# A change to a kernel

A Trainium2 kernel in raw Bass. Each change is traced through the code before it is run; then its result is given, and at the end why.

## The inputs

From the reference program:

~~~python
D_MODEL = 1024
BATCH = 1
SEQ = 1024
DEPTH = 1
CHUNK = 64
PLE_DIM = 256
RET_HEADS = 4
RET_QK_DIM = 64
RET_V_DIM = 128
RET_ROT_BASE = 10000.0
ATT_Q_HEADS = 8
ATT_KV_HEADS = 2
ATT_HEAD_DIM = 64
WINDOW = 128
WINDOW_CHUNKS = WINDOW // CHUNK
ROPE_THETA = 500000.0
ROPE_DIM = ATT_HEAD_DIM // 4
D_FF = 2816
CONV_WIDTH = 3
LN_EPS = 1e-5
RMS_EPS = 1e-6
NEG_INF = -1e30
ALPHA = (2.0 * DEPTH) ** 0.25
BETA = (8.0 * DEPTH) ** -0.25
RET_Q_W = RET_HEADS * RET_QK_DIM
RET_V_W = RET_HEADS * RET_V_DIM
ATT_Q_W = ATT_Q_HEADS * ATT_HEAD_DIM
ATT_KV_W = ATT_KV_HEADS * ATT_HEAD_DIM
IN_WIDTHS = (RET_Q_W, RET_Q_W, RET_V_W, RET_V_W, ATT_Q_W, ATT_KV_W, ATT_KV_W)
IN_SCALES = (1.0, 1.0, BETA, 1.0, 1.0, 1.0, BETA)
IN_SPLITS = tuple(int(s) for s in np.cumsum(IN_WIDTHS)[:-1])
IN_COLS = sum(IN_WIDTHS)
MIX_WIDTH = RET_V_W + ATT_Q_W
kernel_name = "hybrid_retention_swa_sink_layer"
_drawn_inputs = setup_inputs
def setup_inputs(seed: int = 0) -> dict:
    key = jax.random.key(seed)
    ks = jax.random.split(key, 16)
    def nrm(k, shape, scale):
        return jax.random.normal(k, shape, jnp.float32) * scale
    x = nrm(ks[0], (BATCH, SEQ, D_MODEL), 1.0)
    p = nrm(ks[1], (DEPTH, BATCH, SEQ, PLE_DIM), 1.0)
    positions = (jax.random.randint(ks[2], (BATCH, 1), 0, 4096, jnp.int32)
                 + jnp.arange(SEQ, dtype=jnp.int32)[None, :])
    col_scale = jnp.concatenate([jnp.full((w,), s, jnp.float32) for w, s in zip(IN_WIDTHS, IN_SCALES)])
    w_in = nrm(ks[3], (DEPTH, D_MODEL, IN_COLS), D_MODEL ** -0.5) * col_scale
    w_out = nrm(ks[4], (DEPTH, MIX_WIDTH, D_MODEL), MIX_WIDTH ** -0.5 * BETA)
    attn_sinks = nrm(ks[5], (DEPTH, ATT_Q_HEADS), 0.5)
    ln1_g = 1.0 + nrm(ks[6], (DEPTH, D_MODEL), 0.02)
    ln1_b = nrm(ks[7], (DEPTH, D_MODEL), 0.02)
    w_up = nrm(ks[8], (DEPTH, D_MODEL, 2 * D_FF), D_MODEL ** -0.5)
    conv_w = nrm(ks[9], (DEPTH, CONV_WIDTH, 2 * D_FF), CONV_WIDTH ** -0.5)
    conv_b = nrm(ks[10], (DEPTH, 2 * D_FF), 0.02)
    w_down = nrm(ks[11], (DEPTH, D_FF, D_MODEL), D_FF ** -0.5 * BETA)
    ln2_g = 1.0 + nrm(ks[12], (DEPTH, D_MODEL), 0.02)
    ln2_b = nrm(ks[13], (DEPTH, D_MODEL), 0.02)
    w_ple_gate = nrm(ks[14], (DEPTH, D_MODEL, D_MODEL), D_MODEL ** -0.5)
    w_ple_proj = nrm(ks[15], (DEPTH, PLE_DIM, D_MODEL), PLE_DIM ** -0.5)
    return {"x": x, "p": p, "positions": positions, "w_in": w_in, "w_out": w_out,
            "attn_sinks": attn_sinks, "ln1_g": ln1_g, "ln1_b": ln1_b, "w_up": w_up,
            "conv_w": conv_w, "conv_b": conv_b, "w_down": w_down, "ln2_g": ln2_g,
            "ln2_b": ln2_b, "w_ple_gate": w_ple_gate, "w_ple_proj": w_ple_proj}
def setup_inputs(seed=0):
    import zlib
    import numpy as np
    out = dict(_drawn_inputs(seed))
    spreads = {}
    factors = {'attn_sinks': 8.0,
     'ln1_g': 2.9,
     'ln1_b': 3.079,
     'conv_b': 7.234,
     'ln2_g': 3.214,
     'ln2_b': 3.055}
    for name, (base, spread) in spreads.items():
        noise = np.random.default_rng([zlib.crc32(name.encode()), seed]).standard_normal(out[name].shape)
        drawn = base * np.exp(spread * noise) if base else spread * noise
        out[name] = __import__('jax').numpy.asarray(drawn.astype(out[name].dtype))
    for name, factor in factors.items():
        out[name] = (out[name] * factor).astype(out[name].dtype)
    return out
~~~

## The kernel

This version passes the check below. Parts that the changes do not touch are left out, as marked.

~~~python
import numpy as np
import concourse.bass as bass
from concourse import mybir
from contextlib import ExitStack
P = 128
TOKENS = 1024
MODEL = 1024
NT = TOKENS // P
NK = MODEL // P
CHUNK = 64
RET_HEADS, RET_QK, RET_V = 4, 64, 128
Q_HEADS, KV_HEADS, HEAD = 8, 2, 64
PLE = 256
FF = 2816
NF = FF // P
PAIRS = NF // 2
# ... lines 17 to 21 left out
W = 512
# ... lines 23 to 26 left out
C_QDEC = C_IDENT + P
C_KDEC = C_QDEC + RET_HEADS
C_SDEC = C_KDEC + RET_HEADS
C_FREQ = C_SDEC + 2
C_MHALF = C_FREQ + NFREQ
# ... lines 32 to 37 stand in the diff
    ALU, ACT, AX = mybir.AluOpType, mybir.ActivationFunctionType, mybir.AxisListType
    ctx = ExitStack()
    with ctx:
        base = nc.sbuf_base + (-nc.sbuf_base) % 64
        def at(name, offset, shape, dt=fp32):
            return nc.alloc_sbuf_tensor_at(name, [P] + list(shape), dt, offset=base + offset)
        KB = 1024
        actT_hi = at("actT_hi", 0, [NK, TOKENS], f32r)
        actT_lo = at("actT_lo", 32 * KB, [NK, TOKENS], f32r)
        RES = 64 * KB
        xT_raw = at("xT_raw", RES, [NK, TOKENS])
        rqk = at("rqk", RES, [NT, 512])
        rvy = at("rvy", RES + 16 * KB, [NT, 512])
        res = at("res", RES, [2, NT, W])
        RNG = 96 * KB
        ring_hi = at("ring_hi", RNG, [RING, W], f32r)
        ring_lo = at("ring_lo", RNG + 24 * KB, [RING, W], f32r)
        down_hi = at("down_hi", RNG, [2, MODEL], f32r)
        down_lo = at("down_lo", RNG + 24 * KB, [2, MODEL], f32r)
        gT_hi = at("gT_hi", RNG + 8 * KB, [2, TOKENS], f32r)
        gT_lo = at("gT_lo", RNG + 32 * KB, [2, TOKENS], f32r)
        up1_hi = at("up1_hi", RNG + 16 * KB, [NK, 256], f32r)
        up1_lo = at("up1_lo", RNG + 40 * KB, [NK, 256], f32r)
        pT_hi = at("pT_hi", RNG, [2, TOKENS], f32r)
        pT_lo = at("pT_lo", RNG + 24 * KB, [2, TOKENS], f32r)
        ple_hi = at("ple_hi", RNG + 8 * KB, [2, MODEL], f32r)
        ple_lo = at("ple_lo", RNG + 32 * KB, [2, MODEL], f32r)
        gw1_hi = at("gw1_hi", RNG + 16 * KB, [4, W], f32r)
        gw1_lo = at("gw1_lo", RNG + 40 * KB, [4, W], f32r)
        RAW = 144 * KB
        w_raw = at("w_raw", RAW, [RAWS, W])
        conv_ab = at("conv_ab", RAW, [2, TOKENS])
        pT_raw = at("pT_raw", RAW, [2, TOKENS])
        sig = at("sig", RAW, [2, W])
        outs = at("outs", RAW + 4 * KB, [2, W])
# ... lines 73 to 79 left out
        MIX = M
# ... lines 81 to 103 left out
        aq = mix("aq", [2, 512])
# ... lines 105 to 109 left out
        gate_raw = at("gate_raw", MIX, [8, W])
        gw0_hi = at("gw0_hi", MIX + 16 * KB, [4, W], f32r)
        gw0_lo = at("gw0_lo", MIX + 24 * KB, [4, W], f32r)
        ple_raw = at("ple_raw", MIX + 32 * KB, [2, MODEL])
# ... lines 114 to 118 left out
        minus_half = cst[:, C_MHALF:C_END]
# ... lines 120 to 134 left out
        vare = small[:, 144:152]
        rstd = small[:, 152:160]
        nbias = small[:, 160:168]
        rsum = small[:, 168:176].rearrange("p (s h) -> p s h", s=2)
        psum = [ctx.enter_context(nc.psum_tensor(f"pair{j}", [P, 2 * W], fp32)) for j in range(4)]
        def bank(b):
            return psum[b // 2][:, (b % 2) * W:(b % 2 + 1) * W]
        def sem(name):
            return ctx.enter_context(nc.semaphore(name))
# ... lines 144 to 150 left out
        gate_in = [sem(f"gate_in{j}") for j in range(8)]
# ... lines 152 to 166 left out
        aqT, aqT_out, a_score, a_max, a_exp, a_prob, a_pT, a_pT_out, a_y = (
            sem(n) for n in ("aqT", "aqT_out", "a_score", "a_max", "a_exp", "a_prob", "a_pT", "a_pT_out", "a_y"))
        a_hi, a_lo, m_T, m_hi, m_lo = (sem(n) for n in ("a_hi", "a_lo", "m_T", "m_hi", "m_lo"))
        n_var, n_rstd, n_bias, n_z, n_gain, n_h, n_T, n_hi, n_lo, n_alpha = (
            sem(n) for n in ("n_var", "n_rstd", "n_bias", "n_z", "n_gain", "n_h", "n_T", "n_hi", "n_lo", "n_alpha"))
        up_hi_s, up_lo_s, dn_hi_s, dn_lo_s = (sem(n) for n in ("up_hi", "up_lo", "dn_hi", "dn_lo"))
        u_done, c_init, c_done, gelu_s, g_mul, g_hi, g_lo, d_done, d_added = (
            sem(n) for n in ("u_done", "c_init", "c_done", "gelu", "g_mul", "g_hi", "g_lo", "d_done", "d_added"))
        gw_hi, gw_lo, gw_used, pl_hi, pl_lo, pl_done, gt_done, sig_s, gt_mul, gt_add = (
            sem(n) for n in ("gw_hi", "gw_lo", "gw_used", "pl_hi", "pl_lo", "pl_done", "gt_done", "sig",
                             "gt_mul", "gt_add"))
        def f32(ap):
            return ap.bitcast(fp32)
        items = [(b, k) for b in BLOCKS for k in range(NK)]
        first_unit = {b: j * NT for j, b in enumerate(BLOCKS)}
        N_ACT_UNITS = 5 * NT
        OUT0, OUT1 = first_unit["out0"], first_unit["out1"]
        def tok(t, n=P):
            return slice(t * P, t * P + n)
        up_hi_t, up_lo_t = (up0_hi, up1_hi), (up0_lo, up1_lo)
        gw_hi_t, gw_lo_t = (gw0_hi, gw1_hi), (gw0_lo, gw1_lo)
        block = ctx.enter_context(nc.Block())
        @block.sync
        def _(sp):
            def weight(n):
                b, k = items[n]
                c = COLS[b]
                if n >= RAWS:
                    sp.wait_ge(w_lo, n - RAWS + 1)
# ... lines 196 to 200 left out
                sp.dma_start(w_raw[:, n % RAWS, 0:c], src).then_inc(w_in_s[n % RAWS], 16)
            def residual(u):
                if u >= 2:
                    sp.wait_ge(res_done, u - 1)
                else:
                    sp.wait_ge(r_gated, NT)
                sp.dma_start(stage[:, u % 2, :], x[tok(u % NT), (u // NT) * W:(u // NT + 1) * W])\
                    .then_inc(xres_in[u % 2], 16)
            for k in range(NK):
                sp.dma_start(xT_raw[:, k, :], xT[k * P:(k + 1) * P, :]).then_inc(xT_in[k], 16)
                weight(k)
                if k == 2:
                    sp.dma_start(cst[:, :], cst_in).then_inc(cst_in_s, 16)
                    sp.dma_start(posi.bitcast(mybir.dt.int32), pos).then_inc(pos_in_s, 16)
                    sp.dma_start(sink, sinks).then_inc(pos_in_s, 16)
                    sp.dma_start(convp[:, :, :], conv).then_inc(conv_in_s, 16)
# ... lines 217 to 226 left out
            sp.wait_ge(a_lo, NT)
            for j in range(2):
                sp.dma_start(gains[:, j, :, :], ln[j].partition_broadcast(P)).then_inc(gains_in, 16)
            residual(NT)
            residual(NT + 1)
            for f in range(2):
                sp.dma_start(up_raw[:, f, :], ff_up[f]).then_inc(up_in[f], 16)
            for u in range(NT + 2, 2 * NT):
                residual(u)
            sp.wait_ge(res_done, 2 * NT)
            for f in range(2):
                sp.dma_start(down_raw[:, f, :], ff_down[f]).then_inc(down_in[f], 16)
            sp.wait_ge(n_h, NT)
            for j in range(2):
                sp.dma_start(gains[:, j, :, :], ln[2 + j].partition_broadcast(P)).then_inc(gains_in, 16)
            with sp.Fori(1, PAIRS) as i:
                for f in range(2):
                    sp.wait_ge(up_lo_s, i * 2 + (f - 1))
                    sp.dma_start(up_raw[:, f, :], ff_up[bass.ds(i * 2 + f, 1), :, :].rearrange("o p n -> (o p) n")).then_inc(up_in[f], 16)
                for f in range(2):
                    sp.wait_ge(dn_lo_s, i * 2 + (f - 1))
                    sp.dma_start(down_raw[:, f, :], ff_down[bass.ds(i * 2 + f, 1), :, :].rearrange("o p n -> (o p) n")).then_inc(down_in[f], 16)
            sp.wait_ge(up_lo_s, 2 * PAIRS)
            for k in range(NK):
                sp.dma_start(gate_raw[:, k, :], w_gate[k * P:(k + 1) * P, 0:W]).then_inc(gate_in[k], 16)
            sp.wait_ge(dn_lo_s, 2 * PAIRS)
            for k in range(2):
                sp.dma_start(ple_raw[:, k, :], w_ple[k * P:(k + 1) * P, :]).then_inc(ple_in, 16)
            sp.wait_ge(g_lo, 2 * PAIRS)
            for k in range(2):
                sp.dma_start(pT_raw[:, k, :], pT[k * P:(k + 1) * P, :]).then_inc(ple_in, 16)
            for k in range(NK):
                sp.wait_ge(gw_lo, k + 1)
                sp.dma_start(gate_raw[:, k, :], w_gate[k * P:(k + 1) * P, W:2 * W]).then_inc(gate_in[k], 16)
            for u in range(2 * NT):
                h, t = divmod(u, NT)
                sp.wait_ge(gt_add, u + 1)
                sp.dma_start(out[tok(t), h * W:(h + 1) * W], outs[:, u % 2, :]).then_inc(out_s[u % 2], 16)
            for j in range(2):
                sp.wait_ge(out_s[j], 16 * NT)
        @block.tensor
        def _(pe):
            mm = nc.tensor.matmul
            def three(dst, a_h, a_l, b_h, b_l, first, last):
                mm(dst, a_h, b_h, start=first, stop=False)
                mm(dst, a_h, b_l, start=False, stop=False)
                return mm(dst, a_l, b_h, start=False, stop=last)
            def product(u, k, dst, n):
# ... lines 275 to 281 stand in the diff
                elif u - 2 < N_ACT_UNITS:
                    pe.wait_ge(taken, u - 1)
                else:
                    pe.wait_ge(res_done, u - 2 - OUT0 + 1)
                for k in range(NK):
# ... lines 287 to 292 stand in the diff
                last.then_inc(dense, 1)
            for k in range(NK):
                pe.wait_ge(x_lo, k + 1)
                pe.wait_ge(w_lo, k + 1)
                for t in range(NT):
                    last = product(t, k, bank(t), k)
# ... lines 299 to 302 left out
            for b in ("v", "akv"):
                for t in range(NT):
                    unit(first_unit[b] + t)
            def transpose(dst, src):
                return nc.tensor.transpose(dst, src, ident)
# ... lines 308 to 314 left out
            def ak_transpose(t):
# ... lines 316 to 318 left out
                transpose(bank(3)[:, 0:P], akv[:, t, 0:P]).then_inc(akT, 1)
# ... lines 320 to 347 left out
            def aq_transpose(t):
                pe.wait_ge(arotq_s, t + 1)
                if t:
                    pe.wait_ge(m_lo, t)
                for c in range(4):
                    last = transpose(bank(2)[:, tok(c)], aq[:, t % 2, tok(c)])
                last.then_inc(aqT, 1)
            def att_scores(t):
# ... lines 356 to 361 left out
                for e in range(2):
                    n = 2 * t + e
                    dst = bank(4 + e).rearrange("p (c g k) -> p c g k", c=2, g=KV_HEADS)
# ... lines 365 to 384 left out
            def att_output(t):
# ... lines 386 to 389 left out
                for e in range(2):
                    pt = probsT[:, e, :, :].rearrange("p (c g) q -> p c g q", c=2)
                    for g in range(KV_HEADS):
                        v = akv[:, t, P + g * HEAD:P + (g + 1) * HEAD] if e else \
                            v_even[:, t, g * HEAD:(g + 1) * HEAD]
                        last = mm(bank(3)[g * HEAD:(g + 1) * HEAD, e * 256:(e + 1) * 256], v, pt[:, :, g, :],
                                  start=True, stop=True)
                last.then_inc(a_y, 1)
            def mix_transpose(t):
                pe.wait_ge(r_gated, t + 1)
                pe.wait_ge(aqT_out, t + 1)
                for h in range(RET_HEADS):
                    last = transpose(bank(2)[:, tok(h)], rvy[:, t, tok(h)])
                last.then_inc(m_T, 1)
            for t in range(NT):
                ret_transpose(t)
                ak_transpose(t)
                unit(first_unit["gate"] + t)
                ret_scores(t)
# ... lines 409 to 420 stand in the diff
                    att_output(s - 3)
                if 1 <= s <= NT:
                    mix_transpose(s - 1)
                if 2 <= s <= NT + 1:
# ... lines 425 to 427 left out
            for t in range(3, NT):
                pe.wait_ge(m_lo, t + 1)
                pe.wait_ge(a_lo, t + 1)
                unit(OUT0 + t)
            def norm_transpose(n):
                t, pair = n % NT, psum[2 + n % 2]
                pe.wait_ge(n_h, n + 1)
                if n >= 2:
                    pe.wait_ge(n_lo, n - 1)
                elif n == 0:
                    pe.wait_ge(a_exp, 2 * NT)
                else:
                    pe.wait_ge(a_pT_out, 2 * NT)
                for k in range(NK):
                    last = transpose(pair[:, tok(k)], res[:, k // 4, t, tok(k % 4)])
                last.then_inc(n_T, 1)
# ... lines 444 to 447 left out
            def up_half(f, part, half):
                w_h, w_l = up_hi_t[f], up_lo_t[f]
                dst = psum[part][:, half * W:(half + 1) * W]
                cols, toks = slice(part * P, (part + 1) * P), slice(half * W, (half + 1) * W)
# ... lines 452 to 455 left out
            def up(f, i):
                pe.wait_ge(up_lo_s, i * 2 + (f + 1))
                for part in range(2):
                    pe.wait_ge(c_done, i * 4 + (2 * f + part - 1))
                    for half in range(2):
                        last = up_half(f, part, half)
                    last.then_inc(u_done, 1)
            pe.wait_ge(up_lo_s, 1)
            pe.wait_ge(n_lo, 4)
            pe.wait_ge(res_done, 2 * NT)
            up_half(0, 0, 0)
            norm_transpose(NT - 2)
            up_half(0, 1, 0)
            norm_transpose(NT - 1)
            pe.wait_ge(n_lo, NT)
            up_half(0, 0, 1).then_inc(u_done, 1)
            up_half(0, 1, 1).then_inc(u_done, 1)
            pe.wait_ge(up_lo_s, 2)
            for part in range(2):
                pe.wait_ge(c_done, part + 1)
# ... lines 476 to 494 stand in the diff
            with pe.Fori(2, PAIRS) as i:
# ... lines 496 to 530 stand in the diff
            def copy(dst, src):
                return A(dst, src, ACT.Copy)
            def used(n):
                b, k = divmod(n, NK)
# ... lines 535 to 538 left out
            def weight_hi(n):
# ... lines 540 to 543 left out
                copy(ring_hi[:, n % RING, 0:c], w_raw[:, n % RAWS, 0:c]).then_inc(w_hi, 1)
# ... lines 545 to 548 left out
            def take(u, dst, func=ACT.Copy):
                act.wait_ge(dense, u + 1)
                c = COLS[items[u][0]]
                A(dst, bank(u if u < NT else u % 2)[:, 0:c], func).then_inc(taken, 1)
            for k in range(NK):
                act.wait_ge(xT_in[k], 16)
                copy(actT_hi[:, k, :], xT_raw[:, k, :]).then_inc(x_hi, 1)
# ... lines 556 to 561 left out
            A(trig[:, 1, :, :], trig[:, 1, :, :], ACT.Sin).then_inc(sine_s, 1)
            A(trig[:, 0, :, :], trig[:, 0, :, :], ACT.Sin, scale=0.5).then_inc(sine_s, 1)
# ... lines 564 to 583 left out
            def ret_out(t):
# ... lines 585 to 588 left out
                A(square[:, :], bank(7), ACT.Square).then_inc(r_sq, 1)
# ... lines 590 to 597 left out
            def aq_transposed(t):
                act.wait_ge(aqT, t + 1)
                act.wait_ge(a_score, 2 * t) if t else act.wait_ge(r_ms, NT)
                copy(qT_att[:, :, :, :].rearrange("p e c i -> p c e i"),
                     bank(2).rearrange("p (c e i) -> p c e i", c=4, e=2)).then_inc(aqT_out, 1)
# ... lines 603 to 608 left out
            def mix_hi(t):
                act.wait_ge(m_T, t + 1)
                copy(actT_hi[:, 0:4, tok(t)], bank(2).rearrange("p (h q) -> p h q", h=4)).then_inc(m_hi, 1)
            def probs_transposed(t):
                for e in range(2):
# ... lines 614 to 616 left out
                    copy(probsT[:, e, :, :], bank(6 + e)).then_inc(a_pT_out, 1)
            def exps(t):
                for e in range(2):
# ... lines 620 to 626 left out
                    dst = bank(4 + e).rearrange("p (b k) -> p b k", b=4)
                    for b in range(4):
                        A(probs[:, e, b, 0:keys], dst[:, b, 0:keys], ACT.Exp, bias=sneg[:, e, b:b + 1],
                          scale=HEAD ** -0.5, accum_out=ssum[:, e, b:b + 1])
                    A(sinke[:, e, :], sinkd[:, e, :], ACT.Exp).then_inc(a_exp, 1)
            for s in range(NT + 3):
# ... lines 633 to 640 stand in the diff
                    next_weights(5, s - NT)
                if s == 0:
                    ret_out(NT - 1)
                if s >= 3:
# ... lines 645 to 653 left out
            def norm_z(n):
                t = n % NT
                act.wait_ge(n_bias, n + 1)
                r = res[:, :, t, :]
                A(r, r, ACT.Identity, bias=nbias[:, t:t + 1], scale=rstd[:, t:t + 1]).then_inc(n_z, 1)
            def norm_hi(n):
                act.wait_ge(n_T, n + 1)
                copy(actT_hi[:, :, tok(n % NT)], psum[2 + n % 2][:, :].rearrange("p (k q) -> p k q", k=NK))\
                    .then_inc(n_hi, 1)
            def residual_scaled(n):
                r = res[:, :, n % NT, :]
                A(r, r, ACT.Copy, scale=ALPHA).then_inc(n_alpha, 1)
            def up_split_hi(f, i):
                act.wait_ge(up_in[f], i * 16 + 16)
                act.wait_ge(u_done, i * 4 + (2 * f - 2)) if not isinstance(i, int) or i else None
                copy(up_hi_t[f][:, :, :], up_raw[:, f, :].rearrange("p (k n) -> p k n", k=NK)).then_inc(up_hi_s, 1)
            for t in range(NT + 1):
                if t:
                    norm_z(t - 1)
                if t >= 2 and t < NT:
                    norm_hi(t - 2)
# ... lines 675 to 680 left out
            for n in (NT - 2, NT - 1):
                norm_hi(n)
                residual_scaled(n)
            def conv_first(f, i):
                for part in range(2):
                    act.wait_ge(u_done, i * 4 + (2 * f + part + 1))
                    if not (isinstance(i, int) and i == 0 and f == 0):
                        act.wait_ge(g_lo, i * 2 + f)
                    par = convp[:, bass.ds(i * 2 + f, 1), part * 4:part * 4 + 4].rearrange("p o n -> p (o n)")
                    A(conv_ab[:, part, :], psum[part][:, :], ACT.Identity, scale=par[:, 2:3], bias=par[:, 3:4])\
                        .then_inc(c_init, 1)
            def gelu(f, i):
                act.wait_ge(c_done, i * 4 + (2 * f + 1))
                A(conv_ab[:, 0, :], conv_ab[:, 0, :], ACT.Gelu_apprx_tanh).then_inc(gelu_s, 1)
            def gated_hi(f, i):
                act.wait_ge(g_mul, i * 2 + (f + 1))
                if not (isinstance(i, int) and i == 0):
                    act.wait_ge(d_done, i * NT)
                copy(gT_hi[:, f, :], conv_ab[:, 0, :]).then_inc(g_hi, 1)
# ... lines 700 to 705 stand in the diff
                if not last:
                    up_split_hi(0, i + 1)
# ... lines 708 to 747 stand in the diff
                act.wait_ge(gt_done, u + 1)
                if u >= 2:
                    act.wait_ge(gt_mul, u - 1)
                else:
                    act.wait_ge(pl_lo, 4)
                A(sig[:, u % 2, :], bank(u % 2), ACT.Sigmoid).then_inc(sig_s, 1)
        @block.vector
        def _(dve):
# ... lines 756 to 760 left out
            def settle():
                n = steps["n"]
                dve.wait_ge(dve_s, n if steps["loop"] is None else steps["loop"] + n)
            def subtract_lo(dst, src, hi):
                return V.tensor_tensor(dst, src, f32(hi), ALU.subtract)
# ... lines 766 to 774 left out
            for k in range(NK):
                dve.wait_ge(x_hi, k + 1)
                subtract_lo(actT_lo[:, k, :], xT_raw[:, k, :], actT_hi[:, k, :]).then_inc(x_lo, 1)
# ... lines 778 to 862 left out
            for t in range(NT):
# ... lines 864 to 886 left out
                if t < NT - 1:
                    dve.wait_ge(r_kv, t + 1)
                    for p in range(2):
                        dst, kv = state[:, (t + 1) % 2, p, :], bank(6)[:, p * 256:(p + 1) * 256]
# ... lines 891 to 929 left out
            for s in range(NT + 3):
# ... lines 931 to 945 left out
                if s >= 3:
                    t = s - 3
                    dve.wait_ge(a_hi, t + 1)
                    for e in range(2):
                        cols = slice(t * P + e * CHUNK, t * P + (e + 1) * CHUNK)
# ... lines 951 to 954 left out
                if 1 <= s <= NT:
                    t = s - 1
                    dve.wait_ge(m_hi, t + 1)
                    subtract_lo(actT_lo[:, 0:4, tok(t)], bank(2).rearrange("p (h q) -> p h q", h=4),
                                actT_hi[:, 0:4, tok(t)]).then_inc(m_lo, 1)
# ... lines 960 to 964 left out
            def norm_stats(n):
                t, s = n % NT, n % 2
                for h in range(2):
                    own(V.bn_stats(bnst[:, s, 6 * h:6 * h + 6], res[:, h, t, :]))
                settle()
                own(V.bn_aggr(mean[:, t, :], bnst[:, s, :]))
                settle()
                V.tensor_scalar(vare[:, t:t + 1], mean[:, t, 1:2], LN_EPS, None, ALU.add).then_inc(n_var, 1)
            def norm_bias(n):
                t = n % NT
                dve.wait_ge(n_rstd, n + 1)
                V.tensor_scalar(nbias[:, t:t + 1], mean[:, t, 0:1], rstd[:, t:t + 1], -1.0, ALU.mult, ALU.mult)\
                    .then_inc(n_bias, 1)
            def norm_gain(n):
                dve.wait_ge(n_z, n + 1)
                dve.wait_ge(gains_in, 32 if n < NT else 64)
                r = res[:, :, n % NT, :]
                V.tensor_tensor(r, r, gains[:, 0, :, :], ALU.mult).then_inc(n_gain, 1)
            def norm_lo(n):
                dve.wait_ge(n_hi, n + 1)
                subtract_lo(actT_lo[:, :, tok(n % NT)], psum[2 + n % 2][:, :].rearrange("p (k q) -> p k q", k=NK),
                            actT_hi[:, :, tok(n % NT)]).then_inc(n_lo, 1)
            def up_split_lo(f, i):
                dve.wait_ge(up_hi_s, i * 2 + (f + 1))
                subtract_lo(up_lo_t[f][:, :, :], up_raw[:, f, :].rearrange("p (k n) -> p k n", k=NK),
                            up_hi_t[f][:, :, :]).then_inc(up_lo_s, 1)
            for t in range(NT + 1):
                if t:
# ... lines 993 to 1002 stand in the diff
                    up_split_lo(0, 0)
                if t == 5:
                    up_split_lo(1, 0)
            for n in (NT - 2, NT - 1):
                norm_lo(n)
            def conv_taps(f, i):
                for part in range(2):
                    dve.wait_ge(c_init, i * 4 + (2 * f + part + 1))
                    par = convp[:, bass.ds(i * 2 + f, 1), part * 4:part * 4 + 4].rearrange("p o n -> p (o n)")
                    for back in (1, 2):
                        c, u = conv_ab[:, part, back:TOKENS], psum[part][:, 0:TOKENS - back]
                        ins = V.scalar_tensor_tensor(out=c, in0=u, scalar=par[:, 2 - back:3 - back], in1=c,
                                                     op0=ALU.mult, op1=ALU.add)
                        if back == 1:
                            own(ins)
                            settle()
                    ins.then_inc(c_done, 1)
            def gated(f, i):
                dve.wait_ge(gelu_s, i * 2 + (f + 1))
                dve.wait_ge(c_done, i * 4 + (2 * f + 2))
                V.tensor_tensor(conv_ab[:, 0, :], conv_ab[:, 0, :], conv_ab[:, 1, :], ALU.mult).then_inc(g_mul, 1)
                dve.wait_ge(g_hi, i * 2 + (f + 1))
                subtract_lo(gT_lo[:, f, :], conv_ab[:, 0, :], gT_hi[:, f, :]).then_inc(g_lo, 1)
# ... lines 1026 to 1050 stand in the diff
            with dve.Fori(1, PAIRS - 1) as i:
                steps["loop"], steps["n"] = i * own_per_turn, before - own_per_turn
                turn(i, False, False)
# ... lines 1054 to 1103 stand in the diff
            G.memset(qT_ret[:, :, :, :, :], 0.0).then_inc(zero_s, 1)
            G.memset(kT_att[:, :, :], 0.0).then_inc(zero_s, 1)
            G.memset(v_even[:, 0, :], 0.0).then_inc(zero_s, 1)
            pool.wait_ge(zero_s, 3)
            for t in range(NT):
                pool.wait_ge(taken, 2 * NT + t + 1)
                own_rows, next_rows = slice(0, CHUNK), slice(CHUNK, P)
                G.tensor_copy(v_even[own_rows, t, :], akv[own_rows, t, P:2 * P]).then_inc(veven_s, 1)
                pool.wait_ge(veven_s, 2 * t + 1)
                if t < NT - 1:
                    G.tensor_copy(v_even[next_rows, t + 1, :], akv[next_rows, t, P:2 * P]).then_inc(veven_s, 1)
                    pool.wait_ge(veven_s, 2 * t + 2)
            for t in range(NT):
# ... lines 1117 to 1119 left out
                G.tensor_tensor(rms[:, t % 2, :], rsum[:, t % 2, :], minus_half, ALU.pow).then_inc(r_rms, 1)
                if t == 1:
                    pool.wait_ge(rot_s, NT)
                    G.memset(probs[:, 0, :, CHUNK:P], 0.0).then_inc(zero_s, 1)
            def norm_add(n):
# ... lines 1125 to 1139 stand in the diff
    same, later = i // CHUNK == j // CHUNK, i // CHUNK > j // CHUNK
    c = np.zeros((P, C_END), np.float64)
    scale = RET_QK ** -0.5
    for h, g in enumerate(gamma):
        d = np.where(same, g ** np.abs(i - j), np.where(later, g ** np.maximum(i - j, 0), 0.0))
# ... lines 1145 to 1156 left out
def kernel(x, p, positions, w_in, w_out, attn_sinks, ln1_g, ln1_b, w_up, conv_w, conv_b,
# ... lines 1158 to 1166 left out
    aq, akv = 1536 + heads, np.arange(2048, 2304)
# ... lines 1168 to 1191 left out
~~~

## The check

Each version is built for the chip and then run in the instruction-level simulator with its race detector on. The run must end, and the outputs must be finite and agree with the reference within bounds. A version can fail by a data race, a semaphore race, a deadlock, NaN or inf, wrong values, a read of memory that it has not written, or a refusal by the build. The simulator fills memory that was never written with NaN and refuses most reads of bytes that still belong to an earlier tile. The race detector takes semaphore waits and drains, with what follows from them, as order. Queue order serves between TensorE's matmuls and transposes, except in the row-tile case below; on another engine it does not order a compute instruction's write after an earlier compute instruction's read, whatever the distance. It also counts as data races, when nothing orders them, two engines on one PSUM bank and 32-partition quadrant, reads included; two matmuls from different row tiles of one tiling mode into one bank and quadrant; and two Pool instructions in which different Q7 cores both read or both write the same 16 partitions, the cores being counted from each operand's start partition. A wait on an engine's compute instruction covers its earlier compute instructions. Most reads of SBUF or PSUM bytes last written under another tensor's name are refused, padding included.

## Change 1, to the kernel above

~~~diff
--- before.py
+++ after.py
@@ -32,6 +32,7 @@
 C_END = C_MHALF + RET_HEADS
 BLOCKS = ("qk", "v", "akv", "gate", "aq", "out0", "out1")
 COLS = {"qk": 512, "v": 512, "akv": 256, "gate": 512, "aq": 512, "out0": 512, "out1": 512}
+NORM_AHEAD = 2
 RING, RAWS = 12, 4
 def build(nc, xT, x, pT, pos, w_in, w_out, sinks, ln, ff_up, ff_down, conv, w_gate, w_ple, cst_in, out):
     fp32, f32r = mybir.dt.float32, mybir.dt.float32r
@@ -275,7 +276,7 @@
                 t, c = u % NT, COLS[items[n][0]]
                 return three(dst[:, 0:c], actT_hi[:, k, tok(t)], actT_lo[:, k, tok(t)],
                              ring_hi[:, n % RING, 0:c], ring_lo[:, n % RING, 0:c], k == 0, k == NK - 1)
-            def unit(u):
+            def unit(u, midway=None):
                 b, t = u // NT, u % NT
                 if u < NT + 2:
                     pe.wait_ge(taken, u - NT + 1)
@@ -287,6 +288,8 @@
                     n = b * NK + k
                     if t == 0:
                         pe.wait_ge(w_lo, n + 1)
+                    if midway is not None and k == NK // 2:
+                        midway()
                     last = product(u, k, bank(u % 2), n)
                     if t == NT - 1 and k < NK - 1:
                         last.then_inc(w_used, 1)
@@ -409,12 +412,10 @@
                 if t:
                     ret_output(t - 1)
             for s in range(NT + 3):
-                if 1 <= s <= NT:
-                    aq_transpose(s - 1)
                 if s >= NT:
                     pe.wait_ge(m_lo, s - NT + 1)
                     pe.wait_ge(a_lo, s - NT + 1)
-                unit(first_unit["aq"] + s)
+                unit(first_unit["aq"] + s, (lambda: aq_transpose(s - 1)) if 1 <= s <= NT else None)
                 if s == 0:
                     ret_output(NT - 1)
                 if s >= 3:
@@ -476,19 +477,20 @@
                 for half in range(2):
                     last = up_half(1, part, half)
                 last.then_inc(u_done, 1)
+            def down_unit(t, pair):
+                for half in range(2):
+                    cols = slice(half * W, (half + 1) * W)
+                    for f in range(2):
+                        last = three(pair[:, cols], gT_hi[:, f, tok(t)], gT_lo[:, f, tok(t)],
+                                     down_hi[:, f, cols], down_lo[:, f, cols], f == 0, f == 1)
+                last.then_inc(d_done, 1)
             def down_units(i, first):
                 pe.wait_ge(g_lo, i * 2 + 2)
                 pe.wait_ge(dn_lo_s, i * 2 + 2)
                 for t in range(NT):
                     if t > 1 or not first:
                         pe.wait_ge(d_added, i * NT + (t - 1))
-                    for half in range(2):
-                        dst = psum[2 + t % 2][:, half * W:(half + 1) * W]
-                        for f in range(2):
-                            last = three(dst, gT_hi[:, f, tok(t)], gT_lo[:, f, tok(t)],
-                                         down_hi[:, f, half * W:(half + 1) * W],
-                                         down_lo[:, f, half * W:(half + 1) * W], f == 0, f == 1)
-                    last.then_inc(d_done, 1)
+                    down_unit(t, psum[2 + t % 2])
             up(0, 1)
             down_units(0, True)
             up(1, 1)
@@ -496,35 +498,50 @@
                 up(0, i)
                 down_units(i - 1, False)
                 up(1, i)
-            down_units(PAIRS - 1, False)
-            pe.wait_ge(pl_lo, 4)
-            pe.wait_ge(c_done, 4 * PAIRS)
-            for u in range(2 * NT):
+            before = (PAIRS - 1) * NT
+            pe.wait_ge(g_lo, 2 * PAIRS)
+            pe.wait_ge(dn_lo_s, 2 * PAIRS)
+            pe.wait_ge(d_added, before)
+            for t in range(NT):
+                if t >= 3:
+                    pe.wait_ge(d_added, before + t - 2)
+                else:
+                    pe.wait_ge(c_done, 4 * PAIRS)
+                down_unit(t, psum[(3, 0, 1)[t % 3]])
+                if t == NT - 2:
+                    norm_transpose(NT)
+            def gate_unit(u):
                 h, t = divmod(u, NT)
                 if u >= 2:
-                    pe.wait_ge(gt_mul, u - 1)
-                for k in range(2):
-                    last = three(bank(2 + u % 2), pT_hi[:, k, tok(t)], pT_lo[:, k, tok(t)],
-                                 ple_hi[:, k, h * W:(h + 1) * W], ple_lo[:, k, h * W:(h + 1) * W],
-                                 k == 0, k == 1)
-                last.then_inc(pl_done, 1)
+                    pe.wait_ge(sig_s, u - 1)
+                else:
+                    pe.wait_ge(d_added, PAIRS * NT)
                 if h == 0:
+                    pe.wait_ge(n_lo, NT + t + 1)
+                for k in range(NK):
                     if t == 0:
-                        pe.wait_ge(d_added, NT * PAIRS)
-                    norm_transpose(NT + t)
-                    pe.wait_ge(n_lo, NT + t + 1)
-                if u >= 2:
-                    pe.wait_ge(sig_s, u - 1)
-                for k in range(NK):
-                    n = h * NK + k
-                    if t == 0:
-                        pe.wait_ge(gw_lo, n + 1)
+                        pe.wait_ge(gw_lo, h * NK + k + 1)
+                    if k == NK // 2 and h == 0 and t + 1 < NT:
+                        norm_transpose(NT + t + 1)
                     last = three(bank(u % 2), actT_hi[:, k, tok(t)], actT_lo[:, k, tok(t)],
                                  gw_hi_t[k // 4][:, k % 4, :], gw_lo_t[k // 4][:, k % 4, :],
                                  k == 0, k == NK - 1)
                     if t == NT - 1 and k < NK - 1:
                         last.then_inc(gw_used, 1)
                 last.then_inc(gt_done, 1)
+            def ple_unit(u):
+                h, t = divmod(u, NT)
+                pe.wait_ge(gt_mul, u - 1) if u >= 2 else pe.wait_ge(pl_lo, 4)
+                for k in range(2):
+                    last = three(bank(2 + u % 2), pT_hi[:, k, tok(t)], pT_lo[:, k, tok(t)],
+                                 ple_hi[:, k, h * W:(h + 1) * W], ple_lo[:, k, h * W:(h + 1) * W],
+                                 k == 0, k == 1)
+                last.then_inc(pl_done, 1)
+            for u in range(2 * NT):
+                gate_unit(u)
+                if u:
+                    ple_unit(u - 1)
+            ple_unit(2 * NT - 1)
         @block.scalar
         def _(act):
             A = nc.scalar.activation
@@ -633,8 +650,6 @@
                 if 1 <= s <= NT:
                     aq_transposed(s - 1)
                 if s < NT:
-                    if s >= 2:
-                        act.wait_ge(aqT, s - 1)
                     take(4 * NT + s, aq[:, s % 2, :])
                     next_weights(4, s)
                 else:
@@ -700,6 +715,16 @@
             def down_split_hi(f, i):
                 act.wait_ge(down_in[f], i * 16 + 16)
                 copy(down_hi[:, f, :], down_raw[:, f, :]).then_inc(dn_hi_s, 1)
+            def gate_hi(n):
+                k = n % NK
+                act.wait_ge(gate_in[k], 16 * (n // NK + 1))
+                if n >= NK:
+                    act.wait_ge(gw_used, k + 1) if k < NK - 1 else act.wait_ge(gt_done, NT)
+                elif k == 0:
+                    act.wait_ge(u_done, 4 * PAIRS - 2)
+                elif k == 4:
+                    act.wait_ge(u_done, 4 * PAIRS)
+                copy(gw_hi_t[k // 4][:, k % 4, :], gate_raw[:, k, :]).then_inc(gw_hi, 1)
             def turn(i, last):
                 conv_first(0, i)
                 gelu(0, i)
@@ -708,40 +733,39 @@
                 gated_hi(0, i)
                 for f in range(2):
                     down_split_hi(f, i)
+                if last:
+                    for k in range(4):
+                        gate_hi(k)
                 conv_first(1, i)
                 gelu(1, i)
                 if not last:
                     up_split_hi(1, i + 1)
                 gated_hi(1, i)
+                if last:
+                    for k in range(4, NK):
+                        gate_hi(k)
             act.wait_ge(conv_in_s, 16)
             act.wait_ge(dense, len(BLOCKS) * NT)
             turn(0, False)
             with act.Fori(1, PAIRS - 1) as i:
                 turn(i, False)
             turn(PAIRS - 1, True)
-            def gate_hi(n):
-                k = n % NK
-                act.wait_ge(gate_in[k], 16 * (n // NK + 1))
-                if n >= NK:
-                    act.wait_ge(gw_used, k + 1) if k < NK - 1 else act.wait_ge(gt_done, NT)
-                elif k == 0 or k == 4:
-                    act.wait_ge(u_done, 4 * PAIRS)
-                copy(gw_hi_t[k // 4][:, k % 4, :], gate_raw[:, k, :]).then_inc(gw_hi, 1)
-            for k in range(NK):
-                gate_hi(k)
+            for t in range(3):
+                norm_z(NT + t)
+                if t == 1:
+                    norm_hi(NT)
             act.wait_ge(ple_in, 64)
             act.wait_ge(d_done, NT * PAIRS)
             for k in range(2):
                 copy(pT_hi[:, k, :], pT_raw[:, k, :]).then_inc(pl_hi, 1)
                 copy(ple_hi[:, k, :], ple_raw[:, k, :]).then_inc(pl_hi, 1)
-            norm_z(NT)
-            norm_z(NT + 1)
             for u in range(2 * NT):
                 h, t = divmod(u, NT)
                 if h == 0:
-                    norm_hi(NT + t)
-                    if t + 2 < NT:
-                        norm_z(NT + t + 2)
+                    if t + 1 < NT:
+                        norm_hi(NT + t + 1)
+                    if t + 3 < NT:
+                        norm_z(NT + t + 3)
                     if t == NT - 1:
                         for k in range(NK):
                             gate_hi(NK + k)
@@ -993,10 +1017,11 @@
                     norm_bias(t - 1)
                 if t < NT:
                     residual_add(NT + t)
+                if t:
+                    norm_gain(t - 1)
+                if t < NT:
                     dve.wait_ge(res_done, NT + t + 1)
                     norm_stats(t)
-                if t:
-                    norm_gain(t - 1)
                 if 2 <= t < NT:
                     norm_lo(t - 2)
                 if t == 3:
@@ -1026,25 +1051,36 @@
             def down_split_lo(f, i):
                 dve.wait_ge(dn_hi_s, i * 2 + (f + 1))
                 subtract_lo(down_lo[:, f, :], down_raw[:, f, :], down_hi[:, f, :]).then_inc(dn_lo_s, 1)
-            def down_add(i, t):
+            def down_add(i, t, pair):
                 dve.wait_ge(d_done, i * NT + (t + 1))
                 r = res[:, :, t, :]
-                V.tensor_tensor(r, r, psum[2 + t % 2][:, :].rearrange("p (h n) -> p h n", h=2), ALU.add)\
+                V.tensor_tensor(r, r, psum[pair][:, :].rearrange("p (h n) -> p h n", h=2), ALU.add)\
                     .then_inc(d_added, 1)
+            def gate_lo(n):
+                k = n % NK
+                dve.wait_ge(gw_hi, n + 1)
+                subtract_lo(gw_lo_t[k // 4][:, k % 4, :], gate_raw[:, k, :], gw_hi_t[k // 4][:, k % 4, :])\
+                    .then_inc(gw_lo, 1)
             def turn(i, first, last):
                 conv_taps(0, i)
                 if not first:
                     for t in range(NT):
-                        down_add(i - 1, t)
+                        down_add(i - 1, t, 2 + t % 2)
                 if not last:
                     up_split_lo(0, i + 1)
                 gated(0, i)
                 for f in range(2):
                     down_split_lo(f, i)
+                if last:
+                    for k in range(4):
+                        gate_lo(k)
                 conv_taps(1, i)
                 if not last:
                     up_split_lo(1, i + 1)
                 gated(1, i)
+                if last:
+                    for k in range(4, NK):
+                        gate_lo(k)
             dve.wait_ge(n_alpha, NT)
             turn(0, True, False)
             own_per_turn, before = 4, steps["n"]
@@ -1054,50 +1090,64 @@
             assert steps["n"] == before
             steps["loop"], steps["n"] = None, before + own_per_turn * (PAIRS - 2)
             turn(PAIRS - 1, False, True)
-            def gate_lo(n):
-                k = n % NK
-                dve.wait_ge(gw_hi, n + 1)
-                subtract_lo(gw_lo_t[k // 4][:, k % 4, :], gate_raw[:, k, :], gw_hi_t[k // 4][:, k % 4, :])\
-                    .then_inc(gw_lo, 1)
-            for k in range(NK):
-                gate_lo(k)
-            for t in range(NT):
-                down_add(PAIRS - 1, t)
-                if t < 2:
-                    dve.wait_ge(d_added, (PAIRS - 1) * NT + t + 1)
-                    norm_stats(NT + t)
-            for k in range(2):
-                dve.wait_ge(pl_hi, 2 * k + 1)
-                subtract_lo(pT_lo[:, k, :], pT_raw[:, k, :], pT_hi[:, k, :]).then_inc(pl_lo, 1)
-                dve.wait_ge(pl_hi, 2 * k + 2)
-                subtract_lo(ple_lo[:, k, :], ple_raw[:, k, :], ple_hi[:, k, :]).then_inc(pl_lo, 1)
+            def stats(t):
+                dve.wait_ge(d_added, (PAIRS - 1) * NT + t + 1)
+                norm_stats(NT + t)
+            def add(*tiles):
+                for t in tiles:
+                    down_add(PAIRS - 1, t, (3, 0, 1)[t % 3])
+            add(0)
+            stats(0)
+            add(1)
+            stats(1)
+            add(2)
             norm_bias(NT)
+            add(3)
+            norm_gain(NT)
             norm_bias(NT + 1)
-            dve.wait_ge(d_added, PAIRS * NT)
-            norm_stats(NT + 2)
-            norm_gain(NT)
+            stats(2)
+            add(4)
             norm_gain(NT + 1)
-            for u in range(2 * NT):
+            add(5)
+            norm_bias(NT + 2)
+            add(6)
+            norm_lo(NT)
+            norm_gain(NT + 2)
+            add(7)
+            stats(3)
+            def gate_mul(u):
                 h, t = divmod(u, NT)
-                if h == 0:
-                    if t + 2 < NT:
-                        norm_bias(NT + t + 2)
-                    norm_lo(NT + t)
-                    if t + 3 < NT:
-                        norm_stats(NT + t + 3)
-                    if t + 2 < NT:
-                        norm_gain(NT + t + 2)
-                    if t == NT - 1:
-                        for k in range(NK):
-                            gate_lo(NK + k)
                 dve.wait_ge(pl_done, u + 1)
                 dve.wait_ge(sig_s, u + 1)
                 if u >= 2:
                     dve.wait_ge(out_s[u % 2], 16 * (u // 2))
                 o = outs[:, u % 2, :]
                 V.tensor_tensor(o, bank(2 + u % 2), sig[:, u % 2, :], ALU.mult).then_inc(gt_mul, 1)
-                dve.wait_ge(gt_mul, u + 1)
-                V.tensor_tensor(o, o, res[:, h, t, :], ALU.add).then_inc(gt_add, 1)
+                if h:
+                    dve.wait_ge(gt_mul, u + 1)
+                    V.tensor_tensor(o, o, res[:, h, t, :], ALU.add).then_inc(gt_add, 1)
+            for t in range(NT):
+                if t + 1 < NT:
+                    norm_lo(NT + t + 1)
+                if t + 3 < NT:
+                    norm_bias(NT + t + 3)
+                if t == 0:
+                    for k in range(2):
+                        dve.wait_ge(pl_hi, 2 * k + 1)
+                        subtract_lo(pT_lo[:, k, :], pT_raw[:, k, :], pT_hi[:, k, :]).then_inc(pl_lo, 1)
+                        dve.wait_ge(pl_hi, 2 * k + 2)
+                        subtract_lo(ple_lo[:, k, :], ple_raw[:, k, :], ple_hi[:, k, :]).then_inc(pl_lo, 1)
+                if t + 4 < NT:
+                    stats(t + 4)
+                if t + 3 < NT:
+                    norm_gain(NT + t + 3)
+                if t == NT - 1:
+                    for k in range(NK):
+                        gate_lo(NK + k)
+                if t:
+                    gate_mul(t - 1)
+            for u in range(NT - 1, 2 * NT):
+                gate_mul(u)
         @block.gpsimd
         def _(pool):
             G = nc.gpsimd
@@ -1125,15 +1175,30 @@
                 pool.wait_ge(n_gain, n + 1)
                 r = res[:, :, n % NT, :]
                 G.tensor_tensor(r, r, gains[:, 1, :, :], ALU.add).then_inc(n_h, 1)
-            for first in (0, NT):
-                for n in range(first, first + NT):
-                    t = n % NT
-                    pool.wait_ge(n_var, n + 1)
-                    G.tensor_tensor(rstd[:, t:t + 1], vare[:, t:t + 1], minus_half[:, 0:1], ALU.pow)\
-                        .then_inc(n_rstd, 1)
-                    if t:
-                        norm_add(n - 1)
-                norm_add(first + NT - 1)
+            def gate_add(u):
+                pool.wait_ge(gt_mul, u + 1)
+                o = outs[:, u % 2, :]
+                G.tensor_tensor(o, o, res[:, 0, u, :], ALU.add).then_inc(gt_add, 1)
+            def norm_rstd(n):
+                t = n % NT
+                pool.wait_ge(n_var, n + 1)
+                G.tensor_tensor(rstd[:, t:t + 1], vare[:, t:t + 1], minus_half[:, 0:1], ALU.pow)\
+                    .then_inc(n_rstd, 1)
+            norm_rstd(0)
+            for n in range(1, NT):
+                norm_add(n - 1)
+                norm_rstd(n)
+            norm_add(NT - 1)
+            for t in range(NORM_AHEAD):
+                norm_rstd(NT + t)
+            for t in range(NT):
+                norm_add(NT + t)
+                if t + NORM_AHEAD < NT:
+                    norm_rstd(NT + t + NORM_AHEAD)
+                if t >= NT // 2:
+                    gate_add(t - NT // 2)
+            for u in range(NT // 2, NT):
+                gate_add(u)
 def retention_constants():
     gamma = 1.0 - 2.0 ** (-5.0 - np.arange(RET_HEADS))
     i, j = np.arange(P)[None, :], np.arange(P)[:, None]
~~~

### Trace

1. The hunks in order.
 - `NORM_AHEAD = 2`, a Python constant.
 - `unit` takes `midway`, called at k = 4. `aq_transpose(s-1)` moves inside unit s (bank 2, `aqT`).
 - The last down projection uses pairs 3, 0, 1 in rotation, with `norm_transpose(NT)` inside it.
 - PE tail: `gate_unit` (banks 0/1) and `ple_unit` (banks 2/3), one unit apart.
 - ACT: the `aqT` wait before `take` is dropped. `gate_hi` 0..7 move into the last turn, and three `norm_z` and one `norm_hi` come before the ple copies.
 - DVE: `norm_gain` goes before `norm_stats`. `gate_lo` moves into the last turn. Adds and norms are interleaved, and the final `gt_add` add stays on DVE only for `h == 1`.
 - Pool: new `gate_add` (outs, res, `gt_add`); the rstd/add order changes.

2. Dropped wait before `take(4*NT+s, aq[:, s%2, :])`. Can it overwrite aq while `aq_transpose(s-2)` reads it? That transpose sits inside unit s-1. `take` waits `dense` for unit s, a later PE instruction, and a wait covers earlier ones. DVE's rotation of that slot precedes the transpose through `arotq_s`. Closed.

3. `midway` at s = 8: unit OUT0+0 waits `w_lo` 45 at k = 4 before it calls `aq_transpose(7)`. ACT's `aq_transposed(7)` comes before `next_weights(5, 0)`. Does weight 44 come from that later call? The body of `next_weights` is left out. In the printed aq steps, `take(4*NT+s)` precedes `next_weights(4, s)`. For s = 0 all aq weights must already exist, so block 4's came from calls for block 3. The same scheme puts block 5's weights in calls for block 4. No cycle is shown. Unit s itself waits only for unit s-2's `taken`, so s = 1 and s = 4 run.

4. First norm phase, t = 3: DVE runs bias(2), residual_add, gain(2), stats(3). Pool runs add(2), then rstd(3). Pool's add needs gain(2), issued before stats(3). ACT's `norm_z(2)` precedes `norm_hi(1)`. Consistent.

5. Last down projection. Pairs for t = 0..7 are 3, 0, 1, 3, 0, 1, 3, 0. At t = 3, `d_added` >= before+1 frees pair 3; at t = 7, before+5 frees pair 0, last used by t = 4. For t < 3, `c_done` 4*PAIRS frees pairs 0/1, and `d_added` before frees pair 3. `norm_transpose(NT)` uses pair 2, whose old contents were added before `before` was reached. Closed.

6. Does that interleave stall? DVE reaches add(6) before `norm_lo(NT)`. PE's unit 6 needs adds 0..3. Its transpose needs Pool's `norm_add(NT)`, which needs `norm_gain(NT)`, issued after add(3). ACT runs z(8), z(9), hi(8), z(10). `norm_gain(NT+2)` needs z(10), whose bias(10) precedes `norm_lo(NT)`. Pool gives rstd(10) after add(8), with `n_var` 11 from stats(2). No cycle.

7. Early gate split. `gate_hi(0)` waits `u_done` 4*PAIRS-2, exactly both parts of up(0, last). k = 4 waits 4*PAIRS before overwriting up1 at RNG+16 KB. What gw0 shares at MIX+16 KB is left out. The DMAs into `gate_raw` wait `up_lo_s` 2*PAIRS, reached in the previous turn. DVE's `gate_lo` 0..3 follow ACT's copies, and neither needs up(1, last). Closed as far as printed.

8. PSUM in the tail. `gate_unit(0)` waits all `d_added`, which frees pairs 0, 1 and 3. Banks 0/1 are reused after `sig_s` u-1 and banks 2/3 after `gt_mul` u-1. Transposes alternate pairs 2 and 3 behind `n_lo` n-1. `sig` and `outs` overlay `pT_raw`; the first Sigmoid waits `pl_lo` 4, and DVE's first write to `outs` waits `sig_s`. Closed.

9. DVE/Pool progress in the tail. DVE `gate_mul(2)` at t = 3 needs `out_s[0]` 16, hence `gate_add(0)`. Pool reaches it at t = 4 after add(12) and rstd(14). gain(12) was issued at DVE t = 1, stats(6) at t = 2 and `gt_mul` 1 at t = 1. `gate_mul(3)` at t = 4 needs `gate_add(1)`, after rstd(15) from stats(7) at t = 3. `gate_mul(6)` at t = 7 needs `gate_add(4)`, after add(15) from gain(15) at t = 4. No deadlock.

10. Pool's new add: `G.tensor_tensor(o, o, res[:, 0, u, :], ALU.add)` has SBUF operands only and is the same kind of add as `norm_add`'s on Pool, so it is legal. `gt_mul` u+1 follows through transpose and gate unit, so that read is ordered.

11. `gt_add` now has two producers: Pool for u = 0..7 and DVE for u = 8..15. SP does `sp.wait_ge(gt_add, u + 1)` and then reads `outs[:, u % 2, :]`. Is Pool's eighth increment ordered before DVE's first? DVE's `gate_mul(8)` waits `pl_done` 9, `sig_s` 9 and `out_s[0]` >= 16*4 = 64. The four even outputs before it are u = 0, 2, 4, 6, so the last wait proves `gate_add(6)` and hence `gt_add` = 7. It says nothing about `gate_add(7)`.

12. Could the other waits carry that order? `ple_unit(8)` waits `gt_mul` 7, and Sigmoid 8 waits `gt_mul` 7 and `gt_done` 9. `gate_unit(8)` waits `sig_s` 7 and gate weights. All come from PE, ACT and DVE; none follows Pool's `gate_add(7)`. DVE's own wait `gt_mul` 9 is met by its own multiply. The first DVE wait that requires output 7 is in `gate_mul(9)`: `out_s[1]` >= 64. That is after the u = 8 add has incremented `gt_add`.

13. The values: with `gt_add` at 7, either Pool's `gate_add(7)` or DVE's add for u = 8 may bring 8. SP's wait for u = 7 is `gt_add` >= 8. If DVE comes first, SP stores `outs[:, 1, :]` while Pool may still be adding res to it. The DMA's read and Pool's write are then unordered too. In the old code every `gt_add` came from DVE, so the count named one instruction. The engines run in parallel and synchronise only through semaphores (the Trainium skill, "Trainium Architecture — The Big Picture").

14. Timing probably favours Pool: its add is short, while gate unit 9 is 24 matmuls and comes before the `ple_unit(8)` that DVE's `gate_mul(8)` waits for. Values may thus come out right in the run, but the detector takes waits, not time, as order.

15. Ranking. No certain stall or wrong bank was found in the printed lines. The one fault is the handover of `gt_add` from Pool to DVE at u = 7/8: SP's wait for 8 can be met by either engine's increment. The unordered `outs` read is its consequence and could be reported as a data race instead. The forecast is a semaphore race.

Verdict before the run: it fails with a semaphore race (chance of passing: 6 in 100).

### Result

The version failed with a semaphore race.

~~~text
SemaphoreRace: DVE (I-6310) increments semaphore 210:gt_add from 8 to 9 and is not ordered after SP (I-352)'s wait for it >= 8, which can be met by Pool (I-6500) (incremented it to 8) and also by this update: on hardware the wait may pass after either.
~~~

## Trying a fix

Steps 11 to 13 found it: Pool I-6500 is `gate_add(7)`, DVE I-6310 is the add of `gate_mul(8)`, and SP I-352 waits `gt_add` >= 8 for output 7. A repair can order DVE's first increment after Pool's eighth; a wait just before that add leaves the multiply free.

~~~diff
--- before.py
+++ after.py
@@ -1126,4 +1126,6 @@
                 if h:
                     dve.wait_ge(gt_mul, u + 1)
+                    if u == NT:
+                        dve.wait_ge(gt_add, NT)
                     V.tensor_tensor(o, o, res[:, h, t, :], ALU.add).then_inc(gt_add, 1)
             for t in range(NT):
~~~

DVE's increment from 8 to 9 then follows all eight Pool increments that SP's wait counted, and later DVE increments follow in its order, so waits 1 to 8 need Pool alone. No cycle arises: `gate_add(7)` needs `gt_mul` 8, which DVE issued earlier, and the finished norm adds, never an output of the second half. The remaining risk is a fault later in the tail, or a final value error, that this stop hid. Chance of passing: 90 in 100.

The patched version passed the check.

The patch cures the fault: SP's waits up to 8 now need Pool's adds alone. The pass confirms that no later fault was hidden in this check; the patched version was not run on a chip. `gate_mul(8)`'s add now waits for `gate_add(7)`, so that overlap is given up, while its multiply may still run beside it. Pool keeps its eight adds. The printed lines show no second place to mend. The try's wait is not the only cure: it would also do to order DVE's first increment after SP's wait for 8, for example by a wait for `out_s[1]` >= 64 before that add.

## Why change 1 failed

The deciding rule comes from the message: a wait must not be one that another update can also meet while unordered with it. An increment that the wait did not count is safe when it follows the wait, or follows the increments that the wait counted. Before the change DVE made every one of these adds, so its own order kept the count.

A chip could be harmed (not run there). The Trainium skill, "Trainium Architecture — The Big Picture", says engines run in parallel and synchronise only through semaphores. With DVE first, SP could store `outs[:, 1, :]` before Pool's add of `res` lands. Nothing in the unpatched code guarantees that Pool comes first.

The trace in hindsight. The verdict was right. Steps 11 and 12 decided it, and both recount correctly.

Step 3 is false in "waits only for unit s-2's `taken`": at s = 10, u = 42 and u - 2 = 40 is not below 40, so the wait is `res_done` 1. Step 3's weight schedule was inferred from left-out lines, and step 7 left open what `gw0` shares. The patched version passed with both as they were, which shows no fault there but does not prove the inference.

The unordered `outs` read of step 13 has the same cause, and the patched version orders it: SP's wait for 8 can be met only once Pool's eighth add is done.

To carry over. When a change moves part of a loop's increments to another engine but keeps one semaphore, check at the handover trip that the second engine's first increment is ordered after the consumer's wait for the first engine's last one, or after that last increment itself. With alternating buffer slots, a slot-reuse wait proves what came up to that slot's last trip, and nothing about a later trip in the other slot.
